# A change to a kernel

A Trainium2 kernel in raw Bass. Each change is traced through the code before it is run; then its result is given, and at the end why.

## The inputs

From the reference program:

~~~python
D_MODEL = 2048
BATCH = 1
SEQ = 256
DEPTH = 1
D_MIX = D_MODEL
D_POOL = D_MIX // 4
D_HYENA = 3 * D_MIX // 8
D_GMLP = D_MIX - D_POOL - D_HYENA
POOL_WINDOWS = (2, 4, 8, 16)
N_POOL_GROUPS = len(POOL_WINDOWS)
POOL_GROUP_DIM = D_POOL // N_POOL_GROUPS
HYENA_GROUP_DIM = 128
N_HYENA_GROUPS = D_HYENA // HYENA_GROUP_DIM
FILTER_BANDS = 16
FILTER_EMB = 1 + 2 * FILTER_BANDS
FILTER_HIDDEN = 64
DECAY_TARGET = 1e-2
FAST_DECAY_PCT = 0.3
SLOW_DECAY_PCT = 1.5
CHUNK = 128
GMLP_HEAD_DIM = 128
N_GMLP_HEADS = D_GMLP // GMLP_HEAD_DIM
D_IN_PROJ = D_POOL + 3 * D_HYENA + 2 * D_GMLP
D_FF = 5632
CONV_WIDTH = 3
RMS_EPS = 1e-6
LN_EPS = 1e-5
CHUNK_2 = 64
N_MEM = 256
NORM_EPS = 1e-6
NEG_INF = -1e30
A_HEADS = 8
A_HEAD_DIM = 128
A_WIDTH = A_HEADS * A_HEAD_DIM
A_LEFT_CHUNKS = 8
A_BAND = (A_LEFT_CHUNKS + 1) * CHUNK_2
REL_CLIP = 128
B_HEADS = 16
B_HEAD_DIM = 64
B_WIDTH = B_HEADS * B_HEAD_DIM
DECAY_LORA = 64
ICLR_LORA = 64
GN_EPS = 64e-5
C_HEADS = 4
C_HEAD_DIM = 256
def setup_inputs(seed=0):
    out = dict(first_inputs(seed))
    for name, value in second_inputs(seed + 1).items():
        if name != "x":
            out[name + "_2"] = value
    return out
def setup_inputs(seed=0):
    import zlib
    import numpy as np
    out = dict(_drawn_inputs(seed))
    spreads = {}
    factors = {'pool_b': 5.084,
     'hy_short_b': 6.621,
     'hy_filt_freq1': 8.0,
     'hy_filt_freq2': 8.0,
     'gm_ln_g': 2.891,
     'gm_ln_b': 7.042,
     'ffn_conv_b': 4.235,
     'a_q_g_2': 8.0,
     'a_k_g_2': 8.0,
     'b_mu_w_2': 64.0,
     'b_k_k_2': 64.0,
     'b_k_a_2': 12.271,
     'b_ln_b_2': 22.113,
     'mem_norm_g_2': 8.0,
     'c_q_g_2': 8.0,
     'c_k_g_2': 8.0,
     'a_rel_bias_2': 8.0,
     'b_w2_2': 5.691,
     'b_ln_w_2': 4.678}
    for name, (base, spread) in spreads.items():
        noise = np.random.default_rng([zlib.crc32(name.encode()), seed]).standard_normal(out[name].shape)
        drawn = base * np.exp(spread * noise) if base else spread * noise
        out[name] = jnp.asarray(drawn.astype(out[name].dtype))
    for name, factor in factors.items():
        out[name] = (out[name] * factor).astype(out[name].dtype)
    return out
~~~

## The kernel

This version passes the check below. Parts that the changes do not touch are left out, as marked.

~~~python
from contextlib import ExitStack, contextmanager
from itertools import count
import numpy as np
import concourse.bass as bass
from concourse import mybir
ALU = mybir.AluOpType
ACT = mybir.ActivationFunctionType
F32 = mybir.dt.float32
F32R = mybir.dt.float32r
AX_X = mybir.AxisListType.X
P = 128
T = 256
D = 2048
KT = D // P
HY = 6
# ... lines 16 to 20 left out
HEADS_A = 8
# ... lines 22 to 101 left out
class Counts:
# ... lines 103 to 106 left out
    def next(self, key, by=1):
        self.extra[key] = self.extra.get(key, 0) + by
        return self.now(key)
    def now(self, key):
        return self.base.get(key, 0) + self.extra.get(key, 0)
    @contextmanager
    def loop(self, n, per):
        base, extra = self.base, self.extra
        keys = set(base) | set(extra) | set(per)
        before = {k: base.get(k, 0) + extra.get(k, 0) for k in keys}
        self.base, self.extra = {}, {}
        with self.eng.Fori(0, n) as i:
            for k in keys:
                self.base[k] = before[k] + i * per[k] if k in per else before[k]
            yield i
            moved = {k: v for k, v in self.extra.items() if v}
            assert moved == per, f"one iteration moves {moved}"
        self.base = base
        self.extra = {k: extra.get(k, 0) + n * per.get(k, 0) for k in keys}
def build(nc, a):
    out_ap = a["out"]
    with ExitStack() as ctx:
        def sb(name, shape, dt=F32):
            return ctx.enter_context(nc.sbuf_tensor(name, shape, dt))
        def sem(name):
            return ctx.enter_context(nc.semaphore(name))
        banks = [ctx.enter_context(nc.psum_tensor(f"bank{i}", [P, 512], F32)) for i in range(8)]
# ... lines 134 to 145 left out
        def place(name, shape, at, dt=F32):
            size = 4 * int(np.prod(shape[1:]))
            assert at + size <= usable, (name, at + size, usable)
            placed[name] = at + size
            return nc.alloc_sbuf_tensor_at(name, shape, dt, offset=arena_at + at)
        K = 1024
# ... lines 152 to 174 left out
        gsq = place("gsq", [P, HY, T], 82 * K)
# ... lines 176 to 205 left out
        at = 40 * K
        for n in ("Nt", "b", "k", "Q", "F", "N", "No", "Kt", "b1", "b2", "Vt", "At", "Bt", "Kk", "b3", "AkV", "Y"):
            bd[n] = place("m_" + n, [P, NCH, CHUNK], at)
            at += 2 * K
        at += 4 * K
        BK = place("m_BK", [P, 2, NCH, CHUNK], at)
        at += 2 * K
        small = {}
# ... lines 214 to 220 stand in the diff
        a_rt = small["a_rt"][:, :].rearrange("p (c q t) -> p c q t", c=NCH, q=2)
        prb = place("prb", [P, 384], 20 * K)
        av_t = place("av_t", [P, 2, P], 20 * K + 1536)
        avf = place("avf", [P, T], 21 * K + 1536)
        S = place("S", [P, 2, CHUNK], at)
        SA = place("SA", [P, 2, CHUNK], 19 * K)
        S_dec = place("S_dec", [P, CHUNK], at + 1024)
        at += 1536
        qk = place("qk", [P, 2, T], at)
        qr = place("qr", [P, 2, T], at + 2048)
        az = place("az", [P, T], at + 4096)
        bias_t = place("bias_t", [P, 384], at + 5120)
        stat = place("stat", [P, 16], at + 6656)
        prt = place("prt", [P, 384], at + 2048)
# ... lines 235 to 264 left out
        landed = [sem(f"unit_landed{i}") for i in range(RING)]
        hi_done = sem("hi_done")
        split_done = sem("split_done")
        unit_used = sem("unit_used")
        bank_read = [sem(f"bank_read{i}") for i in range(4)]
        psum_for_dve = sem("psum_for_dve")
        psum_for_act = sem("psum_for_act")
        dve_for_pe = sem("dve_for_pe")
        act_for_pe = sem("act_for_pe")
        dve_for_act = sem("dve_for_act")
        act_for_dve = sem("act_for_dve")
        dve_step = sem("dve_step")
        x_in = [sem(f"x_in{c}") for c in range(4)]
        tab_in = sem("tab_in")
        filt_in = sem("filt_in")
        tables_in = sem("tables_in")
        mixer_in = sem("mixer_in")
        inv_in = sem("inv_in")
        mem_in = [sem(f"mem_in{c}") for c in range(4)]
        lora_in = sem("lora_in")
        free_early = sem("free_early")
# ... lines 286 to 292 stand in the diff
        qk_sums = sem("qk_sums")
        bias_in = sem("bias_in")
        bias_used = sem("bias_used")
        hidden_ready = sem("hidden_ready")
# ... lines 297 to 302 stand in the diff
        def col(name, i=0):
            return par[:, bass.ds(COL[name] + i, 1)]
        def con_(name):
            s, n = CC[name]
            return con[:, s:s + n]
# ... lines 308 to 319 left out
        def _(pool):
# ... lines 321 to 334 left out
            with pool.Fori(0, HEADS_A) as g:
                pool.wait_ge(bias_used, g + 1)
                pool.dma_start(bias_t[:, :], a["bias"][g]).then_inc(bias_in, 16)
# ... lines 338 to 342 left out
        def _(pe):
            n = Counts(pe)
            slots = count()
            def mm(out, lhsT, rhs, start=True, stop=True):
                return pe.matmul(out, lhsT, rhs, start=start, stop=stop, skip_group_check=True)
            def unit(bank, k0, hi, lo, first, last, tiles=2, fresh=True):
                slot = next(slots) % RING
                pe.wait_ge(split_done, n.next("split"))
                o = p2(bank)
# ... lines 352 to 360 left out
            def group(bank, hi, lo, k0=0, units=4, tiles=2, filled=True, arriving=False, ready=None, then=None):
                if filled:
                    pe.wait_ge(bank_read[bank], n.now(("fill", bank)))
                n.next(("fill", bank))
                for u in range(units):
# ... lines 366 to 369 left out
                    unit(bank, k0 + UK * u, hi, lo, u == 0, u == units - 1, tiles)
                    if then and then[0] == u:
                        then[1]()
            def from_dve(k=1):
                pe.wait_ge(dve_for_pe, n.next("dve", k))
            def from_act(k=1):
                pe.wait_ge(act_for_pe, n.next("act", k))
            def norm_sums(*accs, k=2):
                from_dve()
                for i, src in enumerate(accs):
                    for t in range(k):
# ... lines 381 to 386 stand in the diff
            mm(banks[3][0:64, 0:T], fw1[:, :], feat[:, :]).then_inc(psum_for_dve, 1)
            group(1, h_hi, h_lo, filled=False)
            from_act()
            mm(banks[3][0:64, 0:T], fw2[:, :], fh[3][:, :]).then_inc(psum_for_dve, 1)
# ... lines 391 to 402 left out
            for q, (tab, src) in enumerate(((0, f_sum), (1, f_bwd))):
                for f in range(2):
                    for c in range(2):
# ... lines 406 to 411 left out
                        m.then_inc(psum_for_act, 1)
# ... lines 413 to 417 left out
            for c in range(2):
                for half in range(2):
                    b = 3 + 2 * c + half
                    for j in range(3):
                        m = pe.transpose(banks[b][:, j * P:(j + 1) * P], z1[:, 3 * half + j, c * P:(c + 1) * P],
                                         con_("ident"))
                    m.then_inc(psum_for_act, 1)
# ... lines 425 to 445 left out
            for j in range(HY):
                m = mm(banks[6][:, 0:T], con_("ones"), gv[:, j, :], j == 0, j == HY - 1)
# ... lines 448 to 450 left out
            for j in range(HY):
                m = mm(banks[7][:, 0:T], con_("ones"), gsq[:, j, :], j == 0, j == HY - 1)
            m.then_inc(psum_for_act, 1)
            group(0, h_hi, h_lo)
            from_dve()
            for e in range(HY):
# ... lines 457 to 460 left out
                if e % 2:
                    m.then_inc(psum_for_act, 1)
# ... lines 463 to 482 left out
            def mean_square():
                pe.wait_ge(dve_for_pe, tiles_in[7])
                for t in range(2):
                    m = mm(banks[2][:, 0:T], con_("ones"), acc_x[:, t, :], t == 0, t == 1)
                m.then_inc(psum_for_act, 1)
            for half in range(2):
                group(2, h_hi, h_lo, filled=half > 0, ready=None if half else in_order, then=None if half else (1, mean_square))
                group(0, h_hi, h_lo)
                with n.loop(FF_HALF // 2 - 1, {("fill", 0): 1, ("fill", 1): 1, "split": 8}):
                    for b in (1, 0):
                        group(b, h_hi, h_lo)
                for q in range(4):
                    pair = (1, 0) if q % 2 else (2, 3)
                    for b in pair:
                        if half or q or b != 3:
                            pe.wait_ge(bank_read[b], n.now(("fill", b)))
                        n.next(("fill", b))
                    for u in range(11):
# ... lines 501 to 506 left out
                        for kk in range(2):
                            for t in range(4):
                                o = p2(pair[t // 2])[:, t % 2, :]
# ... lines 510 to 517 left out
            ident = con_("ident")
# ... lines 519 to 522 left out
            def eye(hs, c):
                return con_("ident64")[hs, :]
# ... lines 525 to 533 left out
            def part(k, half=None, hi=h_hi, lo=h_lo, banks_of=(0, 1, 0, 1)):
                bank = banks_of[k // 4]
                if half != 1:
                    if k % 4 == 0:
                        pe.wait_ge(bank_read[bank], n.now(("fill", bank)))
# ... lines 539 to 542 left out
                o = p2(bank)
                for kk in {None: range(4), 0: range(2), 1: range(2, 4)}[half]:
                    for t in range(2):
                        wh = w_hi[slot][:, kk, t * P:(t + 1) * P]
                        wl = w_lo[slot][:, kk, t * P:(t + 1) * P]
                        rh, rl = hi[:, (k % 4) * UK + kk, :], lo[:, (k % 4) * UK + kk, :]
                        mm(o[:, t, :], wh, rh, k % 4 == 0 and kk == 0 and t == 0, False)
                        mm(o[:, t, :], wh, rl, False, False)
# ... lines 551 to 566 stand in the diff
                m = {name: of(t) for name, t in bd.items()}
                a_ = lambda hs, c: a_rt[hs, c, 0, :]
                v_ = lambda hs, c: small["v"][hs, c * CHUNK:(c + 1) * CHUNK]
                both = of(small["a_rt"][:, :].rearrange("p (c t) -> p c t", c=NCH))
# ... lines 571 to 575 left out
                q.then_inc(psum_for_act, 1)
# ... lines 577 to 579 left out
                t.then_inc(psum_for_act, 1)
# ... lines 581 to 583 left out
                p.then_inc(psum_for_act, 1)
                q.then_inc(psum_for_act, 1)
# ... lines 586 to 588 left out
                q.then_inc(psum_for_act, 1)
                p.then_inc(psum_for_act, 1)
                r.then_inc(psum_for_act, 1)
# ... lines 592 to 595 left out
                q.then_inc(psum_for_act, 1)
                from_dve()
                mm(banks[7][:, 0:P], qk[:, 0, 0:P], qk[:, 1, 0:P])
                mm(banks[7][:, P:P + T], qk[:, 0, P:T], qk[:, 1, :]).then_inc(psum_for_dve, 1)
# ... lines 600 to 605 left out
                q.then_inc(psum_for_act, 1)
# ... lines 607 to 611 left out
                q.then_inc(psum_for_act, 1)
                p, q = corners(product(b64(5), m["Q"], m["At"]), product(b64(6), m["Q"], m["AkV"]))
                p.then_inc(psum_for_act, 1)
                q.then_inc(psum_for_act, 1)
# ... lines 616 to 619 left out
                p.then_inc(psum_for_act, 1)
                q.then_inc(psum_for_act, 1)
# ... lines 622 to 626 left out
                q.then_inc(psum_for_act, 1)
# ... lines 628 to 630 left out
                t.then_inc(psum_for_act, 1)
# ... lines 632 to 647 left out
                p.then_inc(psum_for_act, 1)
                q.then_inc(psum_for_act, 1)
# ... lines 650 to 699 left out
                units(10)
                from_dve()
                output(3).then_inc(psum_for_act, 1)
                units(11, 0)
# ... lines 704 to 712 stand in the diff
                if k == 1:
                    from_act()
                    pe.wait_ge(lora_in, 16)
                if 1 <= k <= 4:
                    for j in (2 * k - 2, 2 * k - 1):
# ... lines 718 to 720 left out
                        mm(banks[5 + j % 2][:, 0:T], lora[64:128, j * P:(j + 1) * P], lt[64:128, :])\
                            .then_inc(psum_for_act, 1)
                if k == 4:
                    from_act(2)
            for _ in range(HEADS_A - 1):
                late(heads)
            late(part)
            def channel_sums(src, bank=7):
                for s in range(2):
                    m = mm(banks[bank][:, 0:T], con_("ones"), src[:, s, :], s == 0, s == 1)
                m.then_inc(psum_for_act, 1)
# ... lines 732 to 751 left out
            for j in range(4):
# ... lines 753 to 758 left out
                else:
                    pe.wait_ge(bank_read[(j - 1) % 2], n.now(("fill", (j - 1) % 2)))
# ... lines 761 to 764 left out
                    m.then_inc(psum_for_act, 1)
# ... lines 766 to 782 left out
                m.then_inc(psum_for_act, 1)
            from_act(2)
            pe.wait_ge(bank_read[1], n.now(("fill", 1)))
# ... lines 786 to 789 left out
            m.then_inc(psum_for_act, 1)
# ... lines 791 to 804 left out
            final_fill.update({b: n.now(("fill", b)) for b in (0, 1)})
            with n.loop(4, {("fill", 0): 1, ("fill", 1): 1, "split": 8}):
# ... lines 807 to 828 left out
        def _(act):
# ... lines 830 to 833 left out
            def copy(out, in_, scale=1.0):
                return act.activation(out, in_, ACT.Copy, scale=scale)
            def split():
                slot = next(slots) % RING
                u = n.next("unit")
# ... lines 839 to 841 left out
                copy(w_hi[slot][:, :, :], raw[slot][:, :, :]).then_inc(hi_done, 1)
# ... lines 843 to 845 left out
            def group_done():
                act.wait_ge(unit_used, n.now("unit") - RING)
            def psum(k=1):
                act.wait_ge(psum_for_act, n.next("psum", k))
            def from_dve(k=1):
                act.wait_ge(dve_for_act, n.next("dve", k))
            def to_pe(ins):
                ins.then_inc(act_for_pe, 1)
            def to_dve(ins):
                ins.then_inc(act_for_dve, 1)
            def squares(src, sq, arrived):
                for c in range(4):
                    act.wait_ge(arrived[c], 16)
                    cs = slice(4 * c, 4 * c + 4)
                    to_dve(act.activation(sq[:, cs, :], src[:, cs, :], ACT.Square))
            def root_of_mean(dst, src):
                psum()
                to_dve(act.activation(dst, src, ACT.Sqrt, bias=con_("eps6"), scale=1.0 / D))
            def high_halves(f, hi, with_units=False, quarters=range(4)):
                for c in quarters:
                    if with_units:
                        split()
                    cs = slice(4 * c, 4 * c + 4)
                    from_dve()
# ... lines 870 to 875 stand in the diff
            def hyena(p):
                dst = (x0, z1, zv)[p // 3]
                j = 2 * (p % 3)
                b = p % 2
                group_done()
                n.next(("fill", b))
                for s in range(2):
                    m = act.activation(dst[:, j + s, :], p2(b)[:, s, :], ACT.Identity,
                                       bias=col("hy_b", 2 * p + s), scale=col("hy_w", 18 + 2 * p + s))
                to_dve(m)
# ... lines 886 to 898 left out
            for q, dst in enumerate((k_re, k_im)):
                for f in range(2):
                    for c in range(2):
                        psum()
                        to_pe(copy(dst[:, f, c * 384:(c + 1) * 384], banks[3 + (4 * q + 2 * f + c) % 4][:, 0:384]))
# ... lines 904 to 906 left out
            def gelu(p):
# ... lines 908 to 911 left out
                act.activation(dst[:, j:j + 2, :], p2(p % 2), ACT.Gelu_apprx_tanh).then_inc(bank_read[p % 2], 1)
            def y_half(tile, k, s):
                from_dve()
                to_dve(copy(y_hi[:, tile:tile + k, :], y_part[:, s:s + k, :]))
            split4()
            gelu(9)
            for c in range(2):
                for half in range(2):
                    psum()
                    to_pe(copy(zt[:, c, half * 384:(half + 1) * 384], banks[3 + 2 * c + half][:, 0:384]))
# ... lines 922 to 926 left out
            act.activation(gv[:, 4:6, :], p2(1), ACT.Gelu_apprx_tanh).then_inc(bank_read[1], 1)
            split4()
            gelu(12)
            act.wait_ge(bank_read[0], n.now(("fill", 0)))
# ... lines 931 to 934 left out
            to_pe(act.activation(gsq[:, :, :], gv[:, :, :], ACT.Square))
            def pool_in(p, b):
                group_done()
                n.next(("fill", b))
                copy(pool_x[:, 2 * (p - 13):2 * (p - 13) + 2, 8:8 + T], p2(b)).then_inc(bank_read[b], 1)
# ... lines 940 to 942 left out
            to_dve(act.activation(root[:, :], banks[7][:, 0:T], ACT.Sqrt, bias=con_("eps5"), scale=1.0 / D_HY))
# ... lines 944 to 961 left out
            with n.loop(4, {("landed", s): 32 for s in range(RING)} | {"unit": 8, "dve": 2}) as i:
# ... lines 963 to 967 left out
            act.activation(spare[:, 0:1], con_("eps6"), ACT.Sqrt)
# ... lines 969 to 971 left out
            def centre_tap(half, tile, q, b):
                n.next(("fill", b))
                act.wait_ge(bank_read[b], n.now(("fill", b)))
                base = half * (8 * FF_HALF) + tile * 8
                for s in range(2):
                    m = act.activation(conv_o[:, q, s, :], scaled_up[:, q, s, :], ACT.Identity,
                                       bias=col("ffn", base + (4 * s + 3)), scale=col("ffn", base + (4 * s + 1)))
                to_dve(m)
            def silu(q):
                from_dve()
                to_dve(act.activation(conv_o[:, q, 0, :], conv_o[:, q, 0, :], ACT.Silu))
            def hidden_high(tile, q):
                from_dve()
                to_dve(copy(m_hi[:, tile, :], conv_m[:, q, :]))
# ... lines 986 to 992 left out
            for half in range(2):
# ... lines 994 to 996 left out
                with n.loop(FF_HALF // 2 - 1, land(8) | {"unit": 8, "dve": 4, ("fill", 0): 1, ("fill", 1): 1}) as j:
# ... lines 998 to 1005 left out
            act.activation(spare[:, 0:1], con_("eps6"), ACT.Sqrt)
            root_of_mean(root2[:, :], banks[2][:, 0:T])
            from_dve()
            to_dve(act.activation(root3[:, :], root3[:, :], ACT.Sqrt, bias=con_("eps12"), scale=1.0 / D))
# ... lines 1010 to 1013 left out
            copy(lx[:, 1:257], p2(1)[:, 0, :]).then_inc(bank_read[1], 1)
            from_dve()
            to_pe(act.activation(lt[0:64, :], lt[0:64, :], ACT.Tanh))
            def flat(t):
                return t[:, :, :].rearrange("p c t -> p (c t)")
            def keep(name, bank):
                psum()
                to_pe(copy(flat(bd[name]), banks[bank][:, 0:NCH * CHUNK]))
            ep4 = small["ep"][:, :].rearrange("p (c t) -> p c t", c=NCH)
            def heads(k, g):
                split()
                if k % 4 == 3:
                    group_done()
                    n.next(("fill", (k // 4) % 2))
                if k == 3:
                    copy(small["pr"][:, 1:257], p2(0)[:, 0, :])
# ... lines 1030 to 1035 stand in the diff
                    from_dve()
                    to_dve(act.activation(small["sq"][:, :], small["sq"][:, :], ACT.Sqrt))
# ... lines 1038 to 1051 stand in the diff
            def queries(k):
                split()
                if k % 4 == 3:
                    h, b = k // 4, (k // 4) % 2
                    group_done()
                    n.next(("fill", b))
                    copy(cqs[:, 2 * h:2 * h + 2, :], p2(b)).then_inc(bank_read[b], 1)
            def late(units):
# ... lines 1060 to 1062 left out
                to_pe(copy(flat(av_t), banks[7][:, 0:T]))
# ... lines 1064 to 1073 left out
                act.activation(prb[:, 0:P], prb[:, 0:P], ACT.Exp, bias=stat[:, 2:3], accum_out=stat[:, 4:5])
                to_dve(act.activation(prb[:, P:3 * P], prb[:, P:3 * P], ACT.Exp, bias=stat[:, 3:4],
# ... lines 1076 to 1085 left out
                to_pe(copy(prt[:, :], banks[7][:, 0:3 * P]))
# ... lines 1087 to 1090 left out
                for k in range(7, 11):
                    units(k)
                from_dve()
                psum()
# ... lines 1095 to 1106 stand in the diff
            for k in range(16):
                if k == 13:
                    from_dve()
                heads(k, 0)
                if 1 <= k <= 4:
                    for j in (2 * k - 2, 2 * k - 1):
                        psum()
                        act.activation(cum[:, j, :], banks[3 + j % 2][:, 0:T], ACT.Sigmoid, bias=col("w0", j))
                        to_pe(act.activation(icl[:, j, :], banks[5 + j % 2][:, 0:T], ACT.Sigmoid,
                                             bias=col("a0", j)))
                if k == 4:
                    to_dve(copy(spare[:, 1:2], icl[:, 0, 0:1]))
            with n.loop(HEADS_A - 1, {"psum": 21, "dve": 3} | pair_counts) as i:
                late(lambda k: heads(k, i + 1))
            late(queries)
            def query_squares(h):
                act.wait_ge(bank_read[h % 2], n.now(("fill", h % 2)))
                to_pe(act.activation(csq[:, :, :], cqs[:, 2 * h:2 * h + 2, :], ACT.Square))
            query_squares(0)
            for h in range(HEADS_C):
                split()
                psum()
                to_dve(act.activation(croot[:, :], banks[7][:, 0:T], ACT.Sqrt, bias=con_("eps6"),
                                      scale=1.0 / (2 * P)))
# ... lines 1131 to 1133 left out
                for c in MEM_QUARTERS[h]:
                    act.wait_ge(mem_in[c], 16)
                    cs = slice(4 * c, 4 * c + 4)
                    to_dve(act.activation(scratch3[:, cs, :], memx[:, cs, :], ACT.Square))
# ... lines 1138 to 1144 left out
                act.activation(czs[:, 2 * h:2 * h + 2, :], p2(h % 2), ACT.Silu).then_inc(bank_read[h % 2], 1)
            def key_root():
                psum()
                to_dve(act.activation(mroot[:, :], banks[7][:, 0:T], ACT.Sqrt, bias=con_("eps6"),
                                      scale=1.0 / (2 * P)))
            for j in range(4):
# ... lines 1151 to 1157 left out
                to_pe(act.activation(msq[:, :, :], p2(j % 2), ACT.Square))
                copy(cpair[:, :, :], p2(j % 2)).then_inc(bank_read[j % 2], 1)
            for j in range(4):
# ... lines 1161 to 1164 left out
                else:
                    psum()
                    to_pe(copy(mvt[:, :, (j - 1) * 2 * P:j * 2 * P],
# ... lines 1168 to 1170 left out
                for q in range(2):
                    m = act.activation(cp[:, q, :], banks[3][:, q * T:(q + 1) * T], ACT.Exp, scale=1.0 / 16,
                                       bias=cstat[:, 2 + q:3 + q], accum_out=cstat[:, 4 + q:5 + q])
# ... lines 1174 to 1177 left out
                copy(cpair[:, :, :], p2(j % 2)).then_inc(bank_read[j % 2], 1)
# ... lines 1179 to 1185 left out
            with n.loop(4, land(36) | {"unit": 36, "dve": 2, ("fill", 0): 6, ("fill", 1): 6}) as i:
                for j in range(2):
                    for m3 in range(3):
                        split4()
                        group_done()
                        act.wait_ge(bank_read[1], n.now(("fill", 1)))
                        n.next(("fill", 0))
                        act.activation(gate[:, :, :], p2(0), ACT.Tanh, scale=0.5).then_inc(bank_read[0], 1)
# ... lines 1194 to 1200 left out
        def _(dve):
            n = Counts(dve)
            slots = count()
            def split():
                slot = next(slots) % RING
                dve.wait_ge(hi_done, n.next("unit"))
# ... lines 1207 to 1211 left out
            def group_done():
                dve.wait_ge(unit_used, n.now("unit") - RING)
            def psum(k=1):
                dve.wait_ge(psum_for_dve, n.next("psum", k))
            def from_act(k=1):
                dve.wait_ge(act_for_dve, n.next("act", k))
# ... lines 1218 to 1220 left out
            def settle():
                dve.wait_ge(dve_step, n.now("step"))
            def to_pe(ins):
                ins.then_inc(dve_for_pe, 1)
                n.next("to_pe")
            def settle_pe():
                dve.wait_ge(dve_for_pe, n.now("to_pe"))
            def to_act(ins):
                ins.then_inc(dve_for_act, 1)
                n.next("to_act")
            def settle_act():
                dve.wait_ge(dve_for_act, n.now("to_act"))
            def read(ins, b):
                ins.then_inc(bank_read[b], 1)
            def own_bank(b):
                dve.wait_ge(bank_read[b], n.now(("fill", b)))
# ... lines 1237 to 1243 left out
            def low(lo, f, hi):
                return tt(lo, f, hi.bitcast(F32), ALU.subtract)
# ... lines 1246 to 1506 left out
            def hidden_low(tile, q):
                from_act()
                settle_act()
                low(m_lo[:, tile, :], conv_m[:, q, :], m_hi[:, tile, :]).then_inc(hidden_ready, 1)
# ... lines 1511 to 1547 left out
            to_act(tt(root3[:, :], root3[:, :], banks[2][:, T:2 * T], ALU.add))
# ... lines 1549 to 1557 left out
            to_act(stt(lt[:, :], lt[:, :], col("mu_wa"), lx[:, 1:T + 1], ALU.mult, ALU.add))
            settle_act()
            for t in ("pr", "pk", "pv"):
                step(dve.memset(small[t][:, 0:1], 0.0))
            dve.memset(stat[:, 0:1], 0.0).then_inc(bias_used, 1)
            dve.wait_ge(bias_used, 1)
            ep4 = small["ep"][:, :].rearrange("p (c t) -> p c t", c=NCH)
# ... lines 1565 to 1576 left out
            def flat(t):
                return t[:, :, :].rearrange("p c t -> p (c t)")
            sm = small
            shift = lambda t: (sm[t][:, 0:T], sm[t][:, 1:T + 1])
            ident4 = bcast(con_("ident64"), NCH)
            def heads(k, g):
# ... lines 1583 to 1587 left out
                if k == 6:
                    own_bank(0)
                    prev, now = shift("pr")
                    step(tt(sm["t0"][:, :], prev, now, ALU.subtract))
                    prevk, nowk = shift("pk")
                    step(tt(sm["k2"][:, :], prevk, nowk, ALU.subtract))
                    settle()
                    step(stt(sm["r"][:, :], sm["t0"][:, :], rw(MU_R), now, ALU.mult, ALU.add))
                    step(stt(sm["k0"][:, :], sm["k2"][:, :], rw(MU_K), nowk, ALU.mult, ALU.add))
                    settle()
                    step(ts(sm["kk"][:, :], sm["k0"][:, :], rw(K_K)))
                    step(ts(sm["t0"][:, :], icl_g, 1.0, rw(K_A), ALU.subtract, ALU.mult))
                    settle()
                    step(tt(sm["sq"][:, :], sm["kk"][:, :], sm["kk"][:, :], ALU.mult))
                    step(stt(sm["k2"][:, :], sm["t0"][:, :], 1.0, sm["k0"][:, :], ALU.add, ALU.mult))
                    settle()
                    stt(sm["rk"][:, :], sm["r"][:, :], rw(R_K), sm["k2"][:, :], ALU.mult, ALU.mult)\
                        .then_inc(keys_ready, 1)
# ... lines 1606 to 1611 stand in the diff
                    settle()
                    step(stt(sm["v"][:, :], sm["t0"][:, :], rw(MU_V), now, ALU.mult, ALU.add))
                if k == 9:
                    dve.wait_ge(head_sums, n.next("sums"))
                    to_act(ts(sm["sq"][:, :], banks[7][:, 0:T], 1e-24, None, ALU.max))
                    settle()
                    tt(sm["rk"][:, :], banks[7][:, T:2 * T], sm["v"][:, :], ALU.mult).then_inc(sums_read, 1)
                if k == 10:
                    from_act()
                    step(dve.reciprocal(sm["sq"][:, :], sm["sq"][:, :]))
                    settle()
# ... lines 1623 to 1634 stand in the diff
                    to_pe(tt(a_rt[:, :, 1, :], c4(sm["r"][:, :]), ep4[:, :, 1:CHUNK + 1], ALU.mult))
            def queries(k):
                split()
                if k == 9:
# ... lines 1639 to 1643 left out
            def late(units, g):
                units(0)
                psum()
                step(tt(bd["Nt"][:, :, :], b4(3)[:, :, 0:CHUNK], bcast(con_("upper_in"), NCH), ALU.mult))
                step(tt(BK[:, 0, :, :], b4(3)[:, :, CHUNK:P], bcast(con_("upper_eq"), NCH), ALU.mult))
                psum(2)
                step(tt(bd["N"][:, :, :], b64(4), bcast(con_("lower_in"), NCH), ALU.mult))
                to_pe(tt(bd["No"][:, :, :], b64(4), bcast(con_("lower_out"), NCH), ALU.mult))
                step(tt(bd["Kt"][:, :, :], b4(5)[:, :, 0:CHUNK], bcast(con_("upper"), NCH), ALU.mult))
                settle()
# ... lines 1654 to 1660 stand in the diff
                step(stt(qk[:, 0, :], qk[:, 0, :], col("aq_g"), qr[:, 0, :], ALU.mult, ALU.mult))
                to_pe(stt(qk[:, 1, :], qk[:, 1, :], col("ak_g"), qr[:, 1, :], ALU.mult, ALU.mult))
                units(1)
                psum()
                to_pe(tt(bd["Q"][:, :, :], bd["Q"][:, :, :], b64(3), ALU.add))
                psum()
                dve.wait_ge(bias_in, 16 * n.next("bias"))
                stt(prb[:, :], banks[7][:, 0:3 * P], float(P) ** -0.5, bias_t[:, :], ALU.mult, ALU.add)\
                    .then_inc(bias_used, 1)
                dve.wait_ge(bias_used, n.now("bias") + 1)
# ... lines 1671 to 1676 left out
                to_act(ts(stat[:, 2:4], stat[:, 0:2], -1.0))
# ... lines 1678 to 1723 left out
                dve.wait_ge(bank_read[1], n.now(("fill", 1)))
# ... lines 1725 to 1729 left out
                state(2)
                units(8)
                solved(3)
                units(9)
# ... lines 1734 to 1740 stand in the diff
                step(tt(sm["gk"][:, :], banks[4][:, 0:T], sm["groot"][:, :], ALU.mult))
                settle()
                step(ts(sm["gk"][:, :], sm["gk"][:, :], col("rwkv", g * RW_COLS + LN_W),
                        col("rwkv", g * RW_COLS + LN_B), ALU.mult, ALU.add))
                settle()
# ... lines 1746 to 1752 stand in the diff
                if k < 4:
                    residual_normed(range(4 * k, 4 * k + 4))
                    settle()
                if k == 4:
                    from_act()
                if 5 <= k <= 10:
# ... lines 1759 to 1766 stand in the diff
                split()
                from_act()
                step(dve.reciprocal(croot[:, :], croot[:, :]))
                settle()
                for s in range(2):
                    q = cqs[:, 2 * h + s, :]
                    m = stt(q, q, col("cq_g", s), croot[:, :], ALU.mult, ALU.mult)
                    (step, to_act)[s](m)
# ... lines 1775 to 1785 left out
            def keys(j):
# ... lines 1787 to 1789 left out
                for s in range(2):
                    m = stt(mk[:, 2 * j + s, :], cpair[:, s, :], col("ck_g", s), mroot[:, :], ALU.mult, ALU.mult)
                    (step, to_act)[s](m)
            for j in range(4):
                split()
                if j:
                    keys(j - 1)
# ... lines 1797 to 1799 left out
            for j in range(4):
                split()
                if j == 0:
                    keys(3)
# ... lines 1804 to 1810 left out
                to_act(ts(cstat[:, 2:4], cstat[:, 0:2], -1.0 / 16))
# ... lines 1812 to 1825 left out
            for c in range(6):
                from_act()
                cs = slice(4 * c, 4 * c + 4)
                m = low(ya_lo[:, cs, :], yall[:, cs, :], ya_hi[:, cs, :])
            to_pe(m)
            settle_pe()
            with n.loop(4, {"unit": 36, "act": 2, "to_act": 2, "step": 2, ("fill", 0): 6, ("fill", 1): 6,
# ... lines 1833 to 1865 left out
def lay_out(v):
    def tiles(vec):
        return np.ascontiguousarray(vec.reshape(-1, P).T)
    def units(w, cols):
        w = w[:, cols].reshape(-1, UK, P, len(cols) // UN, UN)
        return w.transpose(3, 0, 2, 1, 4).reshape(-1, P, UK * UN)
# ... lines 1872 to 1884 left out
    AQ, AK, AV, AZ, BR, BK_, BV, BZ = (8 * i for i in range(8))
# ... lines 1886 to 1888 left out
    loop = [t for g in range(8) for t in (BR + g, BK_ + g, BV + g, BZ + g, AQ + g, AK + g, AV + g, AZ + g)]
# ... lines 1890 to 1902 left out
    def put(name, cols, at=0):
# ... lines 1904 to 1936 left out
    bias = np.concatenate([rel[:, 0:P, 0:P], rel[:, P:T, :]], axis=2)
# ... lines 1938 to 1963 left out
~~~

## The check

Each version is built for the chip and then run in the instruction-level simulator with its race detector on. The run must end, and the outputs must be finite and agree with the reference within bounds. A version can fail by a data race, a semaphore race, a deadlock, NaN or inf, wrong values, a read of memory that it has not written, or a refusal by the build. The simulator fills memory that was never written with NaN and refuses most reads of bytes that still belong to an earlier tile. The race detector takes semaphore waits and drains, with what follows from them, as order. Queue order serves between TensorE's matmuls and transposes, except in the row-tile case below; on another engine it does not order a compute instruction's write after an earlier compute instruction's read, whatever the distance. It also counts as data races, when nothing orders them, two engines on one PSUM bank and 32-partition quadrant, reads included; two matmuls from different row tiles of one tiling mode into one bank and quadrant; and two Pool instructions in which different Q7 cores both read or both write the same 16 partitions, the cores being counted from each operand's start partition. A wait on an engine's compute instruction covers its earlier compute instructions. Most reads of SBUF or PSUM bytes last written under another tensor's name are refused, padding included.

## Change 1, to the kernel above

~~~diff
--- before.py
+++ after.py
@@ -214,7 +214,11 @@
         for n, w in (("pr", 257), ("pk", 257), ("pv", 257), ("t0", 256), ("r", 256), ("k0", 256), ("v", 256),
                      ("k2", 256), ("kk", 256), ("sq", 256), ("rk", 256), ("bz", 256), ("ep", 260), ("en", 256),
                      ("a_rt", 512)):
-            small[n] = place("s_" + n, [P, w], at)
+            if n == "sq":
+                sqrk = place("s_sqrk", [P, 2, T], at)
+                small["sq"], small["rk"] = sqrk[:, 0, :], sqrk[:, 1, :]
+            elif n != "rk":
+                small[n] = place("s_" + n, [P, w], at)
             at += (4 * w + 31) // 32 * 32
         for i, n in ((0, "o"), (1, "gsq"), (1, "groot"), (0, "gk"), (2, "bon")):
             small[n] = place("s_" + n, [P, T], (16 + i) * K)
@@ -286,7 +290,10 @@
         free_inv = sem("free_inv")
         free_lora = sem("free_lora")
         free_mem = sem("free_mem")
+        ones_rounded = sem("ones_rounded")
         keys_ready = sem("keys_ready")
+        keys_split = sem("keys_split")
+        qk_split = sem("qk_split")
         head_sums = sem("head_sums")
         sums_read = sem("sums_read")
         qk_squared = sem("qk_squared")
@@ -297,6 +304,12 @@
         head_written = sem("head_written")
         merged_ready = sem("merged_ready")
         stored = sem("stored")
+        ones_r = place("ones_r", [P, P], 104 * K + 256, F32R)
+        head_r = place("head_r", [P, P], 105 * K + 256, F32R)
+        s_hi = place("s_hi", [P, 2, T], 74 * K, F32R)
+        s_lo = place("s_lo", [P, 2, T], 76 * K, F32R)
+        g_hi = place("g_hi", [P, T], 57 * K, F32R)
+        g_lo = place("g_lo", [P, T], 59 * K, F32R)
         PROJ = [banks[0], banks[1], banks[3], banks[4]]
         def p2(b):
             return PROJ[b][:, :].rearrange("p (s t) -> p s t", s=2)
@@ -381,6 +394,7 @@
                         m = mm(banks[2][:, i * T:(i + 1) * T], con_("ones"), src[:, t, :], t == 0, t == k - 1)
                 m.then_inc(psum_for_act, 1)
             pe.wait_ge(tab_in, 32)
+            pe.wait_ge(ones_rounded, 1)
             norm_sums(acc)
             group(0, h_hi, h_lo, filled=False, arriving=True)
             pe.wait_ge(filt_in, 3 * 16)
@@ -551,16 +565,18 @@
                         m = mm(o[:, t, :], wl, rh, False, k % 4 == 3 and kk == 3 and t == 1)
                 if half != 0:
                     m.then_inc(unit_used, 1)
+            def two_halves(ones):
+                mm(banks[7][:, :], ones[:, :], s_hi[:, :, :].rearrange("p s t -> p (s t)"), True, False)
+                return mm(banks[7][:, :], ones[:, :], s_lo[:, :, :].rearrange("p s t -> p (s t)"), False, True)
             def heads(k, half=None):
                 part(k, half)
                 if k == 9 and half != 0:
-                    pe.wait_ge(keys_ready, n.next("keys"))
-                    mm(banks[7][:, 0:T], con_("head_ones"), small["sq"][:, :])
-                    mm(banks[7][:, T:2 * T], con_("head_ones"), small["rk"][:, :]).then_inc(head_sums, 1)
-                if k == 12:
+                    pe.wait_ge(keys_split, n.next("keys"))
+                    two_halves(head_r).then_inc(head_sums, 1)
+                if k == 13:
                     pe.wait_ge(sums_read, n.next("sums"))
-                    pe.wait_ge(qk_squared, n.next("qk"))
-                    mm(banks[7][:, :], con_("ones"), qr[:, :, :].rearrange("p s t -> p (s t)")).then_inc(qk_sums, 1)
+                    pe.wait_ge(qk_split, n.next("qk"))
+                    two_halves(ones_r).then_inc(qk_sums, 1)
             def late(units):
                 units(0)
                 from_dve()
@@ -704,9 +720,11 @@
                 from_act()
                 mm(banks[4][:, 0:T], con_("center"), small["o"][:, :]).then_inc(psum_for_act, 1)
                 units(11, 1)
-                from_act()
-                mm(banks[6][:, 0:T], con_("head_ones"), small["gsq"][:, :]).then_inc(psum_for_act, 1)
-                for k in range(12, 16):
+                units(12)
+                from_dve()
+                mm(banks[6][:, 0:T], head_r[:, :], g_hi[:, :], True, False)
+                mm(banks[6][:, 0:T], head_r[:, :], g_lo[:, :], False, True).then_inc(psum_for_act, 1)
+                for k in range(13, 16):
                     units(k)
             for k in range(16):
                 heads(k)
@@ -870,6 +888,8 @@
                     to_dve(copy(hi[:, cs, :], f[:, cs, :]))
             squares(x, scratch, x_in)
             act.wait_ge(tab_in, 32)
+            copy(ones_r[:, :], con_("ones"))
+            copy(head_r[:, :], con_("head_ones")).then_inc(ones_rounded, 1)
             act.activation(spare[:, 0:1], con_("eps6"), ACT.Sqrt)
             root_of_mean(root[:, :], banks[2][:, 0:T])
             high_halves(scratch, h_hi, with_units=True)
@@ -1030,6 +1050,7 @@
                     copy(small["pk"][:, 1:257], p2(0)[:, 1, :]).then_inc(bank_read[0], 1)
                 if k == 7:
                     act.wait_ge(keys_ready, n.next("keys"))
+                    to_dve(copy(s_hi[:, :, :], sqrk[:, :, :]))
                     copy(small["pv"][:, 1:257], p2(1)[:, 0, :])
                     to_dve(act.activation(small["k0"][:, :], p2(1)[:, 1, :], ACT.Tanh, scale=0.5))
                 if k == 9:
@@ -1038,14 +1059,16 @@
                 if k == 11:
                     act.activation(qr[:, :, :], p2(0), ACT.Square).then_inc(qk_squared, 1)
                     copy(qk[:, :, :], p2(0)).then_inc(bank_read[0], 1)
-                if k == 12:
-                    act.wait_ge(qk_sums, n.next("qk"))
-                    to_dve(act.activation(flat(qr), banks[7][:, :], ACT.Sqrt, bias=con_("eps6"), scale=1.0 / P))
+                    act.wait_ge(qk_squared, 2 * n.next("qk") - 1)
+                    copy(s_hi[:, :, :], qr[:, :, :]).then_inc(qk_squared, 1)
                 if k == 13:
                     cg_ = cum[:, bass.ds(g, 1), :].rearrange("p o t -> p (o t)")
                     rate = float(np.exp(-0.5))
                     act.activation(ep4[:, :, 1:65], cg_.rearrange("p (c t) -> p c t", c=NCH), ACT.Exp, scale=-rate)
                     to_dve(act.activation(small["en"][:, :], cg_, ACT.Exp, scale=rate))
+                if k == 14:
+                    act.wait_ge(qk_sums, n.now("qk"))
+                    to_dve(act.activation(flat(qr), banks[7][:, :], ACT.Sqrt, bias=con_("eps6"), scale=1.0 / P))
                 if k == 15:
                     to_pe(copy(avf[:, :], p2(1)[:, 0, :]))
                     to_dve(act.activation(az[:, :], p2(1)[:, 1, :], ACT.Tanh, scale=0.5))
@@ -1095,12 +1118,14 @@
                 copy(small["o"][HALVES[0], :], banks[OUT[0]][HALVES[0], 0:T])
                 to_pe(copy(small["o"][HALVES[1], :], banks[OUT[1]][HALVES[1], 0:T]))
                 psum()
-                to_pe(act.activation(small["gsq"][:, :], banks[4][:, 0:T], ACT.Square))
+                to_dve(act.activation(small["gsq"][:, :], banks[4][:, 0:T], ACT.Square))
+                to_dve(copy(g_hi[:, :], small["gsq"][:, :]))
                 units(11)
+                units(12)
                 psum()
                 to_dve(act.activation(small["groot"][:, :], banks[6][:, 0:T], ACT.Sqrt, bias=con_("eps_gn"),
                                       scale=1.0 / 64))
-                for k in range(12, 16):
+                for k in range(13, 16):
                     units(k)
             ep4 = small["ep"][:, :].rearrange("p (c t) -> p c t", c=NCH)
             pair_counts = land(16) | {"unit": 16, ("fill", 0): 2, ("fill", 1): 2, "keys": 1, "qk": 1}
@@ -1606,6 +1631,8 @@
                     n.next("keys")
                 if k == 8:
                     from_act()
+                    low(s_lo[:, :, :], sqrk[:, :, :], s_hi[:, :, :]).then_inc(keys_split, 1)
+                    from_act()
                     prev, now = shift("pv")
                     step(tt(sm["t0"][:, :], prev, now, ALU.subtract))
                     read(stt(sm["k0"][:, :], sm["k0"][:, :], 1.0, p2(1)[:, 1, :], ALU.add, ALU.mult), 1)
@@ -1623,12 +1650,15 @@
                     step(tt(sm["kk"][:, :], sm["kk"][:, :], sm["sq"][:, :], ALU.mult))
                     settle()
                     step(tt(sm["t0"][:, :], sm["kk"][:, :], icl_g, ALU.mult))
+                if k == 12:
+                    dve.wait_ge(qk_squared, 2 * n.next("qk"))
+                    low(s_lo[:, :, :], qr[:, :, :], s_hi[:, :, :]).then_inc(qk_split, 1)
                 if k == 13:
                     dve.wait_ge(sums_read, n.now("sums"))
                     settle()
                     step(dve.tensor_copy(sm["bon"][:, :], sm["rk"][:, :]))
                     step(dve.tensor_copy(sm["bz"][:, :], sm["k0"][:, :]))
-                    from_act(2)
+                    from_act()
                     step(stt(a_rt[:, :, 0, :], c4(sm["kk"][:, :]), -1.0, ep4[:, :, 0:CHUNK], ALU.mult, ALU.mult))
                     step(tt(bd["b"][:, :, :], c4(sm["t0"][:, :]), c4(sm["en"][:, :]), ALU.mult))
                     step(tt(bd["k"][:, :, :], c4(sm["k2"][:, :]), c4(sm["en"][:, :]), ALU.mult))
@@ -1654,7 +1684,7 @@
                 step(tt(bd["Q"][:, :, :], bd["Nt"][:, :, :], ident4, ALU.add))
                 to_pe(tt(BK[:, 1, :, :], b4(5)[:, :, CHUNK:P], bcast(con_("upper_eq"), NCH), ALU.mult))
                 settle()
-                from_act()
+                from_act(2)
                 read(stt(az[:, :], az[:, :], 1.0, p2(1)[:, 1, :], ALU.add, ALU.mult), 1)
                 step(dve.reciprocal(flat(qr), flat(qr)))
                 settle()
@@ -1734,7 +1764,10 @@
                 settle()
                 to_act(dve.memset(stat[:, 8:9], 0.0))
                 units(10)
+                from_act(2)
+                to_pe(low(g_lo[:, :], sm["gsq"][:, :], g_hi[:, :]))
                 units(11)
+                units(12)
                 from_act()
                 step(dve.reciprocal(sm["groot"][:, :], sm["groot"][:, :]))
                 settle()
@@ -1746,7 +1779,7 @@
                 step(tt(sm["gk"][:, :], sm["gk"][:, :], sm["bon"][:, :], ALU.add))
                 settle()
                 step(stt(y_tile(g + 8), sm["gk"][:, :], 0.5, sm["bz"][:, :], ALU.mult, ALU.mult))
-                for k in range(12, 16):
+                for k in range(13, 16):
                     units(k)
             for k in range(16):
                 heads(k, 0)
@@ -1759,8 +1792,8 @@
                     prefix(k - 5)
                 if k == 11:
                     to_act(dve.memset(ep4[:, :, 0:1], 1.0))
-            with n.loop(HEADS_A - 1, {"unit": 16, "psum": 16, "act": 7, "step": 47, "to_pe": 16, "to_act": 3,
-                                      ("fill", 0): 2, ("fill", 1): 2, "bias": 1, "keys": 1, "sums": 1}) as i:
+            with n.loop(HEADS_A - 1, {"unit": 16, "psum": 16, "act": 10, "step": 47, "to_pe": 17, "to_act": 3,
+                                      ("fill", 0): 2, ("fill", 1): 2, "bias": 1, "keys": 1, "sums": 1, "qk": 1}) as i:
                 late(lambda k: heads(k, i + 1), i)
             late(queries, HEADS_A - 1)
             for h in range(HEADS_C):
~~~

### Trace

1. Hunks in the diff's order.
- Placement: `sq` and `rk` become halves of `sqrk` [P,2,T].
- Semaphores: `ones_rounded`, `keys_split`, `qk_split` are added.
- Tiles: `ones_r`, `head_r`, `s_hi`, `s_lo`, `g_hi`, `g_lo`, all F32R.
- TensorE start: a wait on `ones_rounded`.
- TensorE `heads`: k=9 and k=13 use `two_halves` on bank 7.
- TensorE `late`: the `gsq` sum moves after `units(12)`, into bank 6, in two matmuls.
- ScalarE: rounds the ones; copies `s_hi` at k=7 and k=11; the root of `qr` moves from k=12 to k=14; `gsq` and `g_hi` both signal VectorE; `units(12)` moves.
- VectorE: `s_lo` at k=8 and k=12, `g_lo` after `units(10)`, regrouped `from_act` waits, loop counts act 10, to_pe 17, qk 1.

2. Does `sqrk` keep the layout? `at += (4 * w + 31) // 32 * 32` is 1024 for w=256, so `rk` was directly behind `sq`. A 2048-byte tile covers exactly both, and `at` still advances twice.

3. Do the new tiles overlap printed ones? CHUNK is 64 and NCH is 4 (`ep` holds 260 = 4·65), so each m_ tile of the `bd` loop takes 1 KiB of a 2 KiB step.
- `b1` is 56K to 57K and `b2` 58K to 59K, so `g_hi` at 57K and `g_lo` at 59K fall in the gaps.
- These m_ tiles end their steps at 74K, and `at += 4 * K` leaves 74K to 78K, exactly `s_hi` plus `s_lo`.
- `small` starts at 81920 and takes 3168 + 9216 + 1056 + 1024 + 2048 = 16512, giving 98432. After S, `at` is 99968, and `stat` ends at 99968 + 6656 + 64 = 106688. `ones_r` starts at 106752 and `head_r` at 107776.
- Tiles of left-out lines cannot be compared.

4. Ones: `act.wait_ge(tab_in, 32)` precedes both copies, which are independent of each other. The increment is on the second, a wait on it covers the first, and TensorE waits `ones_rounded` before any use. Closed.

5. Keys at k=6 to 9. VectorE writes `sq`, then `rk` with `keys_ready`. ScalarE waits `keys_ready`, copies `s_hi` and signals; VectorE at k=8 takes that with the first `from_act()`, writes `s_lo` and increments `keys_split`; TensorE waits it. Could `ts(sm["sq"]...)` at k=9 overwrite `sq` under a reader? It follows `head_sums`, which follows `keys_split`, which follows both reads. Closed.

6. Queries at k=11 to 14, first head. ScalarE increments `qk_squared` to 1 on the Square, waits 2·1−1 = 1, copies `s_hi` and increments to 2. VectorE at k=12 waits 2, writes `s_lo` and increments `qk_split`; TensorE sums at k=13; ScalarE waits `qk_sums` at k=14 and overwrites `qr`. For the last head the waits are 15 and 16.
- Is `s_hi` at k=11 still being read by the k=9 matmuls? ScalarE's `from_dve()` at k=9 follows VectorE's `head_sums` wait, so no.
- `s_lo` at k=12 has the same `head_sums` wait.
- `s_hi` of the next head follows `qk_sums`; `s_lo` of the next head follows `from_act(2)` in `late`, whose first signal is the root after `qk_sums`.
- `qr` is overwritten after `qk_sums`, hence after the read by `low`. Closed.

7. Signals from ScalarE to VectorE in `heads`: `s_hi`, tanh of `k0`, root of `sq`, `en`, root of `qr`, `az`. VectorE takes 1, 1 at k=8, 1 at k=10, 1 at k=13, then 2 in `late`. In `late`, `gsq` and `g_hi` come after `units(10)` and are taken by `from_act(2)`. The old 7 plus 1 plus 2 gives 10. `to_pe` gains `g_lo`, 17; the added `low` calls are not steps, so 47 stands.

8. Deadlock: does VectorE's wait for `g_hi` before `units(11)` starve TensorE of unit 11's split? `group_done` waits `n.now("unit") - RING`, so the splits run RING units ahead. That also explains why ScalarE's own `units(11)` could already follow `gsq`, which needs the centring matmul after TensorE's `units(11, 0)`. Unit 12 on TensorE likewise needs earlier splits, and its wait on `bank_read[1]` is met by a read at k=8 or, in the last pass, at k=7. The `from_dve()` after it is met by `g_lo`, which needs only the centring matmul. No cycle appears in the printed lines.

9. Bank 7: TensorE rewrites it at k=13 after `sums_read`, and ScalarE reads it at k=14 after `qk_sums`. In `late` a copy to `av_t` from bank 7 depends on `avf`, signalled at k=15, later on ScalarE's queue than the root. The exact waits there are left out.

10. The group-norm squares on ScalarE are now:
`to_dve(act.activation(small["gsq"][:, :], banks[4][:, 0:T], ACT.Square))`
`to_dve(copy(g_hi[:, :], small["gsq"][:, :]))`
The second instruction reads the 1 KiB per partition that the first writes. Is there a wait between them? The lines are adjacent. `to_dve` only does `ins.then_inc(act_for_dve, 1)`, and `copy` is a bare `act.activation(..., ACT.Copy)`. ScalarE waits on neither `act_for_dve` nor any other semaphore there.

11. Does queue order save the read? The checker takes semaphore waits and drains as order and, among compute instructions, exempts only TensorE's matmuls and transposes, except in the row-tile case. The Trainium skill's VectorE page gives its measured warning for same-engine read-after-write without a semaphore, and includes a ScalarE accumulator output used as the next operation's `scale` being read stale. The SBUF operand here is the same kind of hazard. The same change does guard its other such pair: at k=11, `act.wait_ge(qk_squared, 2 * n.next("qk") - 1)` stands between the Square into `qr` and the copy out of it. `query_squares` likewise waits on the engine's own `bank_read` before rereading `cqs`. So step 10's pair has a write and a read of `small["gsq"]` that nothing orders.

12. Remaining: VectorE's `low` for `g_lo` follows `from_act(2)`, so it is ordered after both. `groot` shares 17K with `gsq`, but ScalarE writes it after `psum()` of the bank 6 sum, which follows `g_lo`; closed. The F32R matmuls pair F32R with F32R, 512 or 256 fp32 columns in one bank, and `low` uses the same bitcast form as the other splits; no build refusal is visible.

13. Weighing: counts, waits and the printed placement hold. The one certain fault is the unordered read of `small["gsq"]` by the `g_hi` copy, present in the first pass through `late` on every schedule. Placement against left-out tiles is only a possibility. The forecast is a failure reported as a data race on ScalarE.

Verdict before the run: it fails with a data race (chance of passing: 5 in 100).

### Result

The version failed with a data race.

~~~text
RaceCondition: Single-core race (core 0)
READ(s_gsq_140) without proper synchronization with prior op WRITE(s_gsq_140) which is Activation instruction #719, but this READ is only synchronized with Activation instructions through #718.
Prior Instruction I-18074 : ACT Activation wait:S[psum_for_act]>=R[Activation_tmp_18071] out=[dt.float32@s_gsq_140_set:[[256, 128], [1, 256]]] in=[dt.float32@bank4_set:[[512, 128], [1, 256]], 0, 1, 0] func=ActivationFunctionType.Square  update:S[act_for_dve]++1
Current Instruction I-18075 : ACT Activation out=[dt.float32r@g_hi_193_set:[[256, 128], [1, 256]]] in=[dt.float32@s_gsq_140_set:[[256, 128], [1, 256]], 0, 1, 0] func=ActivationFunctionType.Copy  update:S[act_for_dve]++1
~~~

## Trying a fix

Step 10 of the trace found this fault. The message's I-18074, Activation instruction #719, is the Square that writes `s_gsq_140`; I-18075 is the Copy into `g_hi_193`, synchronized only through #718. Squaring bank 4 straight into `g_hi` removes the dependent read.

~~~diff
--- before.py
+++ after.py
@@ -1120,5 +1120,5 @@
                 psum()
                 to_dve(act.activation(small["gsq"][:, :], banks[4][:, 0:T], ACT.Square))
-                to_dve(copy(g_hi[:, :], small["gsq"][:, :]))
+                to_dve(act.activation(g_hi[:, :], banks[4][:, 0:T], ACT.Square))
                 units(11)
                 units(12)
~~~

Both squares now read bank 4 after the same `psum()`, and neither reads the other's output. VectorE's `from_act(2)` covers both before forming `g_lo`, so the split still sums to `gsq`, and all signal counts and space stay unchanged. Bank 4 gains a read by the same engine, which `g_lo` orders before TensorE's later writes. The main risk is a hidden fault in later heads or left-out tiles over the new F32R tiles. Chance of passing: 77 in 100.

The patched version passed the check.

The pass confirms that the second Square removes the unordered read and that all signal counts still balance; the patched version was not run on a chip. The patch cures the fault and adds no wait. It gives up only the copy from `gsq`: the square is computed twice, with a second read of `banks[4]`. The pair at k == 11 needs no mending, since its `qk_squared` wait stands between write and read.

## Why change 1 failed

The deciding rule is in the check text: order comes from waits and drains, and among compute instructions queue order serves only between TensorE's matmuls and transposes, except in the row-tile case. An increment of `act_for_dve` therefore orders VectorE, which waits on it, but not ScalarE's own next instruction. Before the change no ScalarE instruction reread `gsq`; its reader was TensorE's matmul, behind `from_act()`.

On a chip the outcome is unclear. The Trainium skill's VectorE page gives measured stale same-engine reads on VectorE, and on ScalarE only for an accumulator output used as `scale`. For a stale finite `g_hi`, `g_lo` is `gsq` minus `g_hi`, so much of the error would cancel in the sum (not run).

The trace in hindsight. The forecast was right, and by the real cause. Steps 10 and 11 decided it and hold: adjacent write and read, an increment with no wait, and the contrast with the guarded pair at k == 11. The recounts hold: `stat` ends at 99968 + 6656 + 64 = 106688, below `ones_r` at 106752; act 7 + 1 + 2 = 10; `to_pe` 16 + 1 = 17; last-head `qk_squared` waits 15 and 16. Steps 3 and 9 left placement and bank 7 open because of left-out lines, and step 8 rests partly on unseen split code. The patched version keeps the placement, the counts and the matmul order and passes, which settles those doubts in the simulator.

To carry over. When a change adds a ScalarE instruction that reads SBUF written by the ScalarE instruction just before it, look for a wait by ScalarE that covers that write, or an explicit drain; an increment that only another engine waits on orders nothing on the writer's own queue unless a chain of waits leads back to the writer.
